# A change to a kernel

A Trainium2 kernel in Tile for eight cores. Each change is traced through the code before it is run; then its result is given, and at the end why.

## The inputs

From the reference program:

~~~python
D_MODEL = 1024
BATCH = 1
SEQ = 512
DEPTH = 1
CHUNK = 64
GDN_HEADS = 4
GDN_DK = 128
GDN_DV = 128
CONV_W = 4
GLA_HEADS = 4
GLA_DK = 64
GLA_DV = 128
GLA_RANK = 16
GLA_NORMALIZER = 16.0
HGRN_HEADS = 4
HGRN_EXPAND = 128
HGRN_DV = 128
LB_FLOOR = 1e-30
N_EXPERTS = 16
N_GROUPS = 4
EXPERTS_PER_GROUP = N_EXPERTS // N_GROUPS
TOP_K = 2
D_FF = 256
ALPHA = (2.0 * DEPTH) ** 0.25
BETA = (8.0 * DEPTH) ** -0.25
LN_EPS = 1e-5
RMS_EPS = 1e-6
GDN_QK = GDN_HEADS * GDN_DK
GDN_V = GDN_HEADS * GDN_DV
GLA_QK = GLA_HEADS * GLA_DK
GLA_V = GLA_HEADS * GLA_DV
HGRN_QK = HGRN_HEADS * HGRN_EXPAND
HGRN_V = HGRN_HEADS * HGRN_DV
SPLIT_SIZES = (GDN_QK, GDN_QK, GDN_V, GDN_HEADS, GDN_HEADS, GDN_V,
               GLA_QK, GLA_QK, GLA_V, GLA_RANK, GLA_V,
               HGRN_QK, HGRN_QK, HGRN_V, HGRN_V,
               D_MODEL, D_MODEL, D_MODEL)
SPLIT_POINTS = tuple(int(v) for v in np.cumsum(SPLIT_SIZES)[:-1])
IN_WIDTH = int(sum(SPLIT_SIZES))
~~~

The reference program's inputs, by name, type and shape, before any split over the cores:

~~~text
x: bfloat16 [1, 512, 1024]
ln0_g: bfloat16 [1024]
ln0_b: bfloat16 [1024]
w_in: bfloat16 [1, 1024, 8728]
gdn_conv: bfloat16 [1, 4, 1536]
gdn_a_log: bfloat16 [1, 4]
gdn_dt_bias: bfloat16 [1, 4]
gdn_norm: bfloat16 [1, 128]
gla_w2: bfloat16 [1, 16, 256]
gla_b2: bfloat16 [1, 256]
gla_norm: bfloat16 [1, 128]
hgrn_lb_logits: bfloat16 [1, 512]
hgrn_norm: bfloat16 [1, 128]
w_br_a: bfloat16 [1, 512, 1024]
w_br_b: bfloat16 [1, 512, 1024]
w_br_c: bfloat16 [1, 512, 1024]
w_out: bfloat16 [1, 1024, 1024]
ln1_g: bfloat16 [1, 1024]
ln1_b: bfloat16 [1, 1024]
w_router: bfloat16 [1024, 16]
router_bias: bfloat16 [16]
w_gate: bfloat16 [1, 16, 1024, 256]
w_up: bfloat16 [1, 16, 1024, 256]
w_down: bfloat16 [1, 16, 256, 1024]
ln2_g: bfloat16 [1, 1024]
ln2_b: bfloat16 [1, 1024]
~~~

## The kernel

This version passes the check below. Parts that the changes do not touch are left out, as marked.

~~~python
from contextlib import contextmanager
import numpy as np
import ml_dtypes
import concourse.bass as bass
from concourse import mybir
BF = mybir.dt.bfloat16
F32 = mybir.dt.float32
ACTF = mybir.ActivationFunctionType
OP = mybir.AluOpType
AX = mybir.AxisListType
ALL = ("core_a", "core_b", "hbm")
G8 = [list(range(8))]
ALPHA = 2.0 ** 0.25
LN_EPS = 1e-5
RMS_EPS = 1e-6
LB_FLOOR = 1e-30
DIAG_CLAMP = 38.0
A_Q, A_K, A_V, A_BETA, A_DT, A_G = 0, 512, 1024, 1536, 1540, 1544
B_Q, B_K, B_V, B_LR, B_G = 2056, 2312, 2568, 3080, 3096
C_Q, C_F, C_I, C_G, M_A = 3608, 4120, 4632, 5144, 5656
def input_shard_spec():
    return {"x": (None, ALL, None), "w_gate": (None, ALL, None, None),
            "w_up": (None, ALL, None, None), "w_down": (None, ALL, None, None)}
def _bf(a):
    return np.asarray(a, dtype=np.float32).astype(ml_dtypes.bfloat16)
def _masks():
    j = np.arange(128)[:, None]
    i = np.arange(128)[None, :]
    ident = (i == j)
    strict = (i > j)
# ... lines 31 to 33 left out
    for s in (16, 32, 64, 128):
        offs.append((i // s == j // s) & (j % s < s // 2) & (i % s >= s // 2))
    d16 = (i >= j) & (i // 16 == j // 16)
    selr = np.zeros((128, 4, 64))
# ... lines 38 to 42 left out
def kernel(tc, ins, outs):
# ... lines 44 to 48 left out
    def enter(c):
        ctx.append(c)
        return c.__enter__()
    P = enter(tc.sbuf_pool(name="sb", bufs=1))
    psum = {}
    pools = [P]
    def sb(shape, dt, name, tag=None):
        return pools[-1].tile(shape, dt, name=name, tag=tag or name)
    def pg(shape, name, dt=F32):
        return psum["g"].tile(shape, dt, name=name, tag="g")
    def pp(shape, name, dt=F32):
        return psum["p"].tile(shape, dt, name=name, tag="p")
    def pq(shape, name, dt=F32):
        return psum["q"].tile(shape, dt, name=name, tag="q")
    @contextmanager
    def scratch(name, g, p, q):
        with tc.sbuf_pool(name="sb" + name, bufs=1) as own, tc.psum_pool(name="pg" + name, bufs=g) as g_, \
                tc.psum_pool(name="pp" + name, bufs=p) as p_, tc.psum_pool(name="pq" + name, bufs=q) as q_:
            pools.append(own)
            psum.update(g=g_, p=p_, q=q_)
            yield
            pools.pop()
    V, S_, T, GP = nc.vector, nc.scalar, nc.tensor, nc.gpsimd
    NOSYNC = mybir.DependencyInfo(mybir.DependencyClass.NoSync, mybir.DependencyReason.DATA)
    SYNC = mybir.DependencyInfo(mybir.DependencyClass.Sync, mybir.DependencyReason.DATA)
    phases = [[] for _ in range(8)]
    heads = {}
    def restart():
        for n in range(8):
            phases[n] = []
        heads.clear()
    def act(out, in_, func, bias=0.0, scale=1.0, ph=1, **kw):
        r = S_.activation(out, in_, func, bias=bias, scale=scale, **kw)
        if ph in heads:
            tc.add_manual_dep(r.ins, heads[ph], NOSYNC, reason="act table order")
        elif ph:
            for n in phases[ph - 1]:
                tc.add_manual_dep(r.ins, n, NOSYNC, reason="act table order")
        phases[ph].append(r.ins.name)
        return r
    def table(name, ph):
        r = S_.preload_act_table_set(name)
        if ph:
            for n in phases[ph - 1]:
                tc.add_manual_dep(r.ins, n, NOSYNC, reason="act table order")
        phases[ph].append(r.ins.name)
        heads[ph] = r.ins.name
    NM = 8
    mk = nc.inline_tensor(_masks(), name="masks")
    id_d = nc.inline_tensor(_bf(np.eye(128)), name="identity")
    selE_d = nc.inline_tensor(_bf(np.repeat(np.eye(16)[:, :, None], 128, axis=2)), name="selE")
    pi = np.arange(128)
    comb = 0.5 * (pi[:, None] % 64 == pi[None, :] % 64)
    triu_d = nc.inline_tensor(np.concatenate([np.triu(np.ones((128, 128))), comb], axis=1).astype(np.float32), name="triu")
    resets = np.ones((128, 512), np.float32)
# ... lines 104 to 107 left out
    S_.dma_start(out=xs[:], in_=ins["x"][0])
    identb_t = sb([128, 128], BF, "identb")
    identb = identb_t[:]
    S_.dma_start(out=identb, in_=id_d[:])
    ln0g = sb([128, 8], BF, "ln0g")
    ln0b = sb([128, 8], BF, "ln0b")
# ... lines 114 to 122 left out
    def M(n):
        return masks[:, n * 128:(n + 1) * 128]
    maskS, m8T, m8, off16, off32, off64, off128, d16 = [M(n) for n in range(NM)]
    selr = masks[:, NM * 128:].rearrange("p (t o) -> p t o", t=4)
    def bc4(m, n=4):
        return m.unsqueeze(1).to_broadcast([128, n, 128])
    snd = sb([128, 6, 512], BF, "snd")
    with tc.psum_pool(name="ppL", bufs=1) as pl:
# ... lines 131 to 133 left out
        ps_wm = pl.tile([128, 512], F32, name="ps_wm", tag="w")
        for _ in range(11):
# ... lines 136 to 146 left out
        def bnstats(x_t, n, name):
            st = sb([64, 2, 6], F32, name + "st")
            for u in range(2):
                V.bn_stats(st[:, u, :], x_t[:, u * 512:(u + 1) * 512])
            mv = sb([64, 2], F32, name + "mv")
            V.bn_aggr(mv[:], st[:])
            return mv
# ... lines 154 to 163 left out
        identf = sb([128, 128], F32, "identf")
        V.tensor_copy(identf[:], identb)
        hTm = P.tile([128, 8, 64], BF, name="hTm", tag="hTm")
        pt0 = pp([128, 8, 64], "pt0", BF)
        for k in range(8):
            T.transpose(pt0[:, k, :], xn0[:, k * 128:(k + 1) * 128], identb[0:64, 0:64])
        for k in range(8):
            if k % 4 < 2:
                V.tensor_scalar(hTm[:, k, :], pt0[:, k, :], g0f[:, k:k + 1], b0f[:, k:k + 1], OP.mult, OP.add)
            else:
                hTm_w = act(hTm[:, k, :], pt0[:, k, :], ACTF.Identity, bias=b0f[:, k:k + 1], scale=g0f[:, k:k + 1], ph=0)
        def after_h(r):
            tc.add_manual_dep(r.ins, hTm_w.ins.name, SYNC, reason="exchange first")
            return r
    hT = sb([128, 8, 8, 64], BF, "hT")
    with tc.collective(replica_groups=G8, shared_outs=[hT[:]], sems=2) as cc:
        for i_ in range(2):
            half = hT[:, :, 4 * i_:4 * i_ + 4, :].rearrange("p r k t -> p r (k t)")
            inc = cc.remote_dma_broadcast_einops(half, hTm[:, 4 * i_:4 * i_ + 4, :].rearrange("p k t -> p (k t)"),
                                                 remote_sem=cc.sems[i_], repeat="R p f -> S p R f")
            cc.wait_inc(cc.sems[i_], inc, acquire=[half])
# ... lines 185 to 217 left out
    def arm_gdn():
        h = pid % 4
        restart()
        W = sb([128, 8, 898], BF, "Wg")
        L_AQ, L_AV, L_AG, L_M, L_BD = 0, 128, 256, 384, 896
# ... lines 223 to 225 left out
        def ldw(loc, off, n):
            return sp.dma_start(out=W[:, :, loc:loc + n], in_=w[:, :, off])
# ... lines 228 to 247 left out
        def proj(ps, loc, ks_, wt_=W):
            for k in ks_:
                T.matmul(ps[:], wt_[:, k, loc:loc + 128], hT[:, :, k, :], start=k == 0, stop=k == 7)
        tg = sb([128, 512], F32, "tg")
        def filler():
            ps_gt = pq([128, 512], "ps_gt")
            for k in range(8):
                proj(ps_gt, L_AG, [k])
# ... lines 256 to 258 left out
            for j in range(4):
                ps_m = pq([128, 512], "ps_m%d" % j)
                for k in range(8):
                    proj(ps_m, L_M + 128 * j, [k])
# ... lines 263 to 268 left out
        def fill(n):
            for _ in range(n):
                next(fillers, None)
        def dwk(u):
            for k in range(4):
                V.tensor_scalar(dw[:, u, k, :], identb, cwf[:, u, k:k + 1], None, OP.mult)
        def convm(u):
            ps_cv = pg([128, 4, 128], "ps_cv%d" % u)
            for c in range(4):
                for k in range(4):
                    T.matmul(ps_cv[:, c, :], xs_[u][:, c * 128 + k:c * 128 + k + 128], dw[:, u, k, :], start=k == 0, stop=k == 3)
            return ps_cv
        def silu2(u, ps_cv):
            th = sb([128, 4, 128], F32, "th%d" % u)
            act(th[:], ps_cv[:], ACTF.Tanh, scale=0.5)
            V.scalar_tensor_tensor(kq2[:, 4 * u:4 * u + 4, :] if u < 2 else v2[:], th[:], 1.0, ps_cv[:], OP.add, OP.mult)
        def bk(t_):
            return t_.unsqueeze(2).to_broadcast([128, 4, 128])
        with tc.manual_schedule(engines={mybir.EngineType.PE, mybir.EngineType.DVE, mybir.EngineType.Activation, mybir.EngineType.Pool}):
            ps_wg = pq([128, 512], "ps_wg")
            for _ in range(16):
                T.matmul(ps_wg[:], wz[:, 0:128], wz[:], start=True, stop=True)
# ... lines 291 to 295 left out
            dwk(0)
            ps_bd = pp([128, 4, 2], "ps_bd")
            ps_k = pg([128, 512], "ps_k")
            def bdm(hk):
                for k in range(4 * hk, 4 * hk + 4):
                    for r in range(8):
                        T.matmul(ps_bd[64 * (r % 2):64 * (r % 2) + 64, r // 2, :], hT[:, r, k, :], W[:, k, L_BD:L_BD + 2],
                                 start=k == 0 and r < 2, stop=k == 7, skip_group_check=True)
# ... lines 304 to 311 left out
            zt = sb([128, 4], F32, "zt")
            V.tensor_scalar(zt[:], bd[:, :, 1], al[:, 1:2], None, OP.add)
            za = sb([128, 4], F32, "za")
            act(za[:], zt[:], ACTF.Abs, ph=0)
# ... lines 316 to 320 left out
            cv_k = convm(0)
            V.tensor_scalar(beta[:], beta[:], 1.0, None, OP.add)
            V.reciprocal(beta[:], beta[:])
            V.scalar_tensor_tensor(za[:], zt[:], 0.0, za[:], OP.max, OP.add)
            gdec = sb([128, 4], F32, "gdec")
            V.tensor_scalar(gdec[:], za[:], expA[:], -1.0, OP.mult, OP.mult)
            ps_c = pp([128, 8], "ps_c")
            T.matmul(ps_c[:, 0:4], triu[:, 0:128], gdec[:], start=True, stop=True)
            T.matmul(ps_c[:, 4:8], ones_f[:], gdec[:], start=True, stop=True)
# ... lines 330 to 333 left out
            for c in range(4):
                V.tensor_scalar(dg[:, c, :], identf[:], cum[:, c:c + 1], None, OP.mult)
            ecum = sb([128, 4], F32, "ecum")
            elast = sb([128, 4], F32, "elast")
# ... lines 338 to 351 left out
            V.reduce_sum(ss[:, 0:4], sq[:, 0:4, :], axis=AX.X)
            V.tensor_scalar(ss[:, 0:4], ss[:, 0:4], 4 * RMS_EPS, None, OP.add)
            GP.tensor_tensor(ss[:, 0:4], ss[:, 0:4], nhalf[:, 0:4], OP.pow)
            cv_q = convm(1)
            ps_v = pp([128, 512], "ps_v")
            proj(ps_v, L_AV, range(8))
            dd = dg
# ... lines 359 to 366 left out
            for c in range(4):
                V.tensor_scalar(kn[:, c, :], kq2[:, c, :], ss[:, c:c + 1], None, OP.mult)
            V.scalar_tensor_tensor(sc[:, 1, :], ss[:, 0:4], -1.0, beta[:], OP.mult, OP.mult)
            for c in range(4):
                V.tensor_scalar(knb[:, c, :], kq2[:, c, :], sc[:, 1, c:c + 1], None, OP.mult)
            def transp4(src, pt):
                for c in range(4):
                    T.transpose(pt[:, c, :], src[:, c, :], identb)
                return pt
            th1 = sb([128, 4, 128], F32, "th1")
# ... lines 377 to 388 left out
            for c in range(4):
                T.matmul(ps_A[:, c, :], knT[:, c, :], knbT[:, c, :], start=True, stop=True)
            def hal(name, tag=None):
                return [sb([128, 2, 128], BF, name + str(u), (tag or name) + str(u))[:] for u in range(2)]
            def mmh(name, *terms):
                ps = pg([128, 2, 128], name)
                for c in range(2):
                    for i, (l, r) in enumerate(terms):
                        lt = l if l is identb else l[:, c, :]
                        rt = r if r is identb else r[:, c, :]
                        T.matmul(ps[:, c, :], lt, rt, start=i == 0, stop=i == len(terms) - 1)
                return ps
            idb2 = identb.unsqueeze(1).to_broadcast([128, 2, 128])
            Pm, PT, PTI, P2, P2T, IP4 = [hal(n) for n in ("Pm", "PT", "PTI", "P2", "P2T", "IP4")]
            X = [hal("X%d" % l, "X%d_" % (l % 2)) for l in range(4)]
            XT = [hal("XT%d" % l, "XT%d_" % (l % 2)) for l in range(5)]
            YT = hal("YT")
            Yl = [hal("Yl%d" % l, "Yl%d_" % (l % 2)) for l in range(4)]
            NT = sb([128, 4, 128], BF, "NT")
# ... lines 408 to 415 left out
            for u in range(2):
                pt_ = pg([128, 2, 128], "pt_P%d" % u, BF)
                for c in range(2):
                    T.transpose(pt_[:, c, :], PT[u][:, c, :], identb)
                S_.copy(Pm[u], pt_[:])
                GP.tensor_tensor(PTI[u], PT[u], idb2, OP.add)
            fill(1)
            noff, noff_t = [], []
            for l, m in enumerate((off16, off32, off64, off128)):
                t_ = sb([128, 4, 128], BF, "noff%d" % l)
                noff_t.append(t_)
                noff.append([t_[:, 0:2, :], t_[:, 2:4, :]])
                if l == 0:
                    GP.tensor_tensor(t_[:], NT[:], bc4(m), OP.mult)
# ... lines 430 to 438 left out
            for u in range(2):
                p2 = mmh("ps_p4", (P2T[u], P2[u]), (identb, identb))
                p1 = mmh("ps_yt", (P2[u], PT[u]), (identb, P2T[u]))
                S_.copy(IP4[u], p2[:])
                V.tensor_tensor(YT[u], p1[:], PTI[u], OP.add)
            cv_v = convm(2)
            for c in range(2, 4):
                act(sq[:, 4 + c, :], kq2[:, 4 + c, :], ACTF.Square, accum_out=ss[:, 4 + c:5 + c])
            V.tensor_scalar(ss[:, 4:8], ss[:, 4:8], 4 * RMS_EPS, None, OP.add)
            for u in range(2):
                p1 = mmh("ps_x", (YT[u], IP4[u]))
                p2 = mmh("ps_xt", (IP4[u], YT[u]))
                S_.copy(X[0][u], p1[:])
# ... lines 452 to 460 left out
            for l in range(4):
                if l == 2:
                    pt_qn = transp4(qn, pp([128, 4, 128], "pt_qn", BF))
                    ps_Q = pp([128, 4, 128], "ps_Q")
                for u in range(2):
                    py = mmh("ps_yl%d" % l, (noff[l][u], X[l][u]))
# ... lines 467 to 473 left out
                if l < 3:
                    for u in range(2):
                        p1 = mmh("ps_xn%d" % l, (XT[l][u], Yl[l][u]), (identb, X[l][u]))
                        S_.copy(X[l + 1][u], p1[:])
                for u in range(2):
                    p2 = mmh("ps_xtn%d" % l, (Yl[l][u], XT[l][u]))
                    V.tensor_tensor(XT[l + 1][u], p2[:], XT[l][u], OP.add)
                if l == 0:
                    V.tensor_scalar(ss[:, 4:8], ss[:, 4:8], 128.0 ** -0.5, None, OP.mult)
                    for c in range(4):
                        V.tensor_scalar(qn[:, c, :], kq2[:, 4 + c, :], ss[:, 4 + c:5 + c], None, OP.mult)
                    GP.tensor_tensor(decI[:], dec[:], bc4(identb), OP.add)
                    V.tensor_scalar(sc[:, 0, :], beta[:], 0.5, None, OP.mult)
                    V.scalar_tensor_tensor(sc[:, 2, :], sc[:, 1, :], -1.0, ecum[:], OP.mult, OP.mult)
                    V.tensor_tensor(sc[:, 3, :], ss[:, 0:4], ektl[:], OP.mult)
# ... lines 489 to 492 left out
                if l == 2:
                    for c in range(4):
                        V.tensor_scalar(vb[:, c, :], v2[:, c, :], sc[:, 0, c:c + 1], None, OP.mult)
                if l == 2:
                    for c in range(4):
# ... lines 498 to 506 left out
            MT = sb([128, 4, 128], BF, "MT")
            GT = sb([128, 4, 128], BF, "GT")
            Sg = sb([128, 4, 128], BF, "Sg")
            def w_(c):
                T.matmul(ps_w[:, c, :], XTf[c], kbe[:, c, :], start=True, stop=True)
            def u_(c):
                T.matmul(ps_u[:, c, :], XTf[c], vb[:, c, :], start=True, stop=True)
# ... lines 514 to 534 left out
            for c in (1, 2, 3):
                T.matmul(ps_G[:, c, :], wt[:, c, :], atT[:, c, :], start=True, stop=True)
            ps_oA = pp([128, 4, 128], "ps_oA")
            fill(1)
            def o_(c):
                T.matmul(ps_oA[:, c, :], ut[:, c, :], atT[:, c, :], start=True, stop=c == 0)
                if c:
                    T.matmul(ps_oA[:, c, :], Sg[:, c, :], GT[:, c, :], start=False, stop=True)
            def Sc_(c):
                ps_Sc = pg([128, 128], "ps_S%d" % c)
                T.matmul(ps_Sc[:], ks[:, c, :], ut[:, c, :], start=True, stop=False)
                T.matmul(ps_Sc[:], MT[:, c, :], Sg[:, c, :], start=False, stop=True)
                V.tensor_copy(Sg[:, c + 1, :], ps_Sc[:])
# ... lines 548 to 561 left out
    def arm_hg():
        h = pid % 4
        restart()
        W = sb([128, 8, 1168], BF, "Wh")
        L_CF, L_LR, L_BQ, L_BK, L_TOK, L_CQ, L_CG, L_BG, L_M = 0, 128, 144, 208, 272, 528, 656, 784, 912
# ... lines 567 to 572 left out
        def ldw(loc, off, n):
            return sp.dma_start(out=W[:, :, loc:loc + n], in_=w[:, :, off])
# ... lines 575 to 594 left out
        def projT(ps, loc, m, wt_=W):
            for k in range(8):
                T.matmul(ps, wt_[:, k, loc:loc + m], hT[:, :, k, :], start=k == 0, stop=k == 7)
# ... lines 598 to 602 left out
        lbm = sb([128, 4], F32, "lbm")
        V.tensor_scalar(lbm[:, 0:1], lb[:, 0:1], LB_FLOOR, None, OP.max)
        V.tensor_scalar(lbm[:, 1:2], lb[:, 0:1], -1.0, 1.0, OP.mult, OP.add)
        qsc = 0.5 * 128.0 ** -0.5
        V.tensor_scalar(lbm[:, 2:3], lb[:, 0:1], qsc, -qsc, OP.mult, OP.add)
        V.tensor_scalar(lbm[:, 3:4], lb[:, 0:1], -qsc, qsc, OP.mult, OP.add)
        ps_f = pp([128, 512], "ps_f")
        projT(ps_f[:], 0, 128, W1)
        Ef = sb([128, 512], F32, "early5")
        act(Ef[:], ps_f[:], ACTF.Exp, scale=-1.0, ph=0)
        V.tensor_scalar(Ef[:], Ef[:], 1e19, None, OP.min)
        L1 = sb([128, 512], F32, "early6")
        sigf = sb([128, 512], F32, "early7")
# ... lines 616 to 618 left out
        act(lgf[:], sigf[:], ACTF.Ln, bias=lbm[:, 0:1], scale=lbm[:, 1:2], ph=0)
        ps_lr = pp([16, 512], "ps_lr")
        projT(ps_lr[:], L_LR, 16)
        lrT = sb([16, 512], BF, "lrT")
        S_.copy(lrT[:], ps_lr[:])
        b2f = sb([128, 1], F32, "b2f")
        V.tensor_copy(b2f[:], b2[:])
        ps_l = pp([128, 256], "ps_l")
        for u in range(2):
            T.matmul(ps_l[64 * u:64 * u + 64, :], w2[:], lrT[:, 256 * u:256 * u + 256], start=True, stop=True)
# ... lines 629 to 639 left out
        for x_ in range(2):
            ps_ti = pq([128, 512], "ps_ti%d" % x_)
            projT(ps_ti[:], L_TOK + 128 * x_, 128)
            vT = sb([128, 512], BF, "vT%d" % x_)
            S_.copy(vT[:], ps_ti[:])
            ps_t = pp([128, 4, 128], "ps_t%d" % x_, BF)
            for c in range(4):
                T.transpose(ps_t[:, c, :], vT[:, c * 128:(c + 1) * 128], identb)
            V.tensor_copy(vtok[:, x_], ps_t[:])
        def diag_attn(nm, width, lg, lscale, qb, kb, vcol, stacked, z6, slot):
            n = width
            EN = V if stacked else GP
# ... lines 652 to 654 left out
            D = sb([128, n], F32, nm + "D16")
# ... lines 656 to 666 left out
            for li, sz in enumerate((128, 64, 32)):
                ko, qo = z6[:, 2 * li, :], z6[:, 2 * li + 1, :]
                hf = sz // 2
                Dl = sb([128, n], F32, nm + "Dl%d" % sz)
                cb = cumt[:].rearrange("p (b s) -> p b s", s=sz)
                db = Dl[:].rearrange("p (b s) -> p b s", s=sz)
                nb = n // sz
                mid = cb[:, :, hf - 1:hf].to_broadcast([128, nb, hf])
                EN.tensor_tensor(db[:, :, 0:hf], mid, cb[:, :, 0:hf], OP.subtract)
                EN.tensor_tensor(db[:, :, hf:sz], cb[:, :, hf:sz], mid, OP.subtract)
                el = sb([128, n], BF, nm + "el%d" % sz)
                act(el[:], Dl[:], ACTF.Exp, scale=lscale)
                eb = el[:].rearrange("p (b s) -> p b s", s=sz)
                V.tensor_tensor(ko.rearrange("p (b s) -> p b s", s=sz)[:, :, 0:hf], eb[:, :, 0:hf],
                                kb[:].rearrange("p (b s) -> p b s", s=sz)[:, :, 0:hf], OP.mult)
                V.tensor_tensor(qo.rearrange("p (b s) -> p b s", s=sz)[:, :, hf:sz], eb[:, :, hf:sz],
                                qb[:].rearrange("p (b s) -> p b s", s=sz)[:, :, hf:sz], OP.mult)
                kos.append(ko)
                qos.append(qo)
            eq = sb([128, n], BF, nm+"eq")
            act(eq[:], cumt[:], ACTF.Exp, scale=lscale)
# ... lines 688 to 697 left out
            def sl(t_, c, a=0, b=128):
                if stacked:
                    return t_[64 * (c // 2):64 * (c // 2) + 64, (c % 2) * 128 + a:(c % 2) * 128 + b]
                return t_[:, c * 128 + a:c * 128 + b]
# ... lines 702 to 704 left out
            for u, cs in enumerate(groups):
                ps_D = pp([128, ng, 128], nm + "psD%d" % u)
                ps_O = pp([128, ng, 128], nm + "psO%d" % u)
                for i, c in enumerate(cs):
                    T.matmul(ps_D[:, i, :], sl(en, c), sl(ep, c), start=True, stop=True)
                for i, c in enumerate(cs):
                    T.matmul(ps_O[:, i, :], sl(kos[0], c), sl(qos[0], c), start=True, stop=False, skip_group_check=True)
                    for b in range(2):
                        T.matmul(ps_O[64 * b:64 * b + 64, i, 64 * b:64 * b + 64], sl(kos[1], c, 64 * b, 64 * b + 64),
                                 sl(qos[1], c, 64 * b, 64 * b + 64), start=False, stop=False, skip_group_check=True)
                    for b in range(4):
                        T.matmul(ps_O[32 * b:32 * b + 32, i, 32 * b:32 * b + 32], sl(kos[2], c, 32 * b, 32 * b + 32),
                                 sl(qos[2], c, 32 * b, 32 * b + 32), start=False, stop=b == 3, skip_group_check=True)
                Au = At[:, cs[0]:cs[0] + ng, :]
                V.tensor_tensor(Au, ps_D[:], bc4(d16, ng), OP.mult)
                V.tensor_tensor(Au, ps_O[:], Au, OP.add)
            dk = 64 if stacked else 128
            pt_k = pp([128, 4, dk], nm + "ptk", BF)
            kst = sb([128, 4, dk], BF, nm + "kst")
            if stacked:
                for u in range(2):
                    T.transpose(pt_k[:, 2 * u:2 * u + 2, :].rearrange("p a b -> p (a b)"), ek[:, u * 128:(u + 1) * 128], identb)
                S_.copy(kst[:].rearrange("p (hh cc) d -> p cc hh d", hh=2), pt_k[:].rearrange("p (cc hh) d -> p cc hh d", cc=2))
            else:
                for c in range(4):
                    T.transpose(pt_k[:, c, :], ek[:, c * 128:(c + 1) * 128], identb)
                S_.copy(kst[:], pt_k[:])
            vv = vtok[:, vcol]
            ps_U = pp([128, 3, 128], nm + "psU")
            Sf = sb([128, 4, 128], F32, nm + "Sf")
            Sb = sb([128, 4, 128], BF, nm + "Sb")
            def part(c):
                return slice(64 * (c // 2), 64 * (c // 2) + 64) if stacked else slice(0, 128)
            for c in range(3):
                T.matmul(ps_U[part(c), c, :], kst[:, c, :], vv[:, c, :], start=True, stop=True)
            V.tensor_copy(Sb[part(1), 1, :], ps_U[part(0), 0, :])
            V.tensor_copy(Sf[part(0), 1, :], ps_U[part(0), 0, :])
            for c in (1, 2):
                dlc = dl[part(c), (c % 2 if stacked else c):(c % 2 if stacked else c) + 1]
                V.scalar_tensor_tensor(Sf[part(c), c + 1, :], Sf[part(c), c, :], dlc, ps_U[part(c), c, :], OP.mult, OP.add)
                V.tensor_copy(Sb[part(c + 1), c + 1, :], Sf[part(c), c + 1, :])
                if stacked and c == 1:
                    V.tensor_copy(Sf[part(2), 2, :], Sf[part(1), 2, :])
            for u, cs in enumerate(groups):
                ps_o = pp([128, ng, 128], nm + "pso%d" % u)
                for i, c in enumerate(cs):
                    T.matmul(ps_o[:, i, :], vv[:, c, :], At[:, c, :], start=True, stop=c == 0)
                    if c:
                        T.matmul(ps_o[:, i, :], Sb[part(c), c, :], sl(qi, c), start=False, stop=True)
                S_.copy(snd[:, slot, cs[0] * 128:(cs[0] + ng) * 128], ps_o[:].rearrange("p c i -> p (c i)"))
        ps_cq = pq([128, 512], "ps_cq")
        projT(ps_cq[:], L_CQ, 128)
        thq = sb([128, 512], F32, "thq")
        act(thq[:], ps_cq[:], ACTF.Tanh, scale=0.5)
        cqb = sb([128, 512], BF, "cqb")
        V.scalar_tensor_tensor(cqb[:], thq[:], 1.0, ps_cq[:], OP.add, OP.mult)
        kcb = sb([128, 512], BF, "kcb")
        GP.tensor_scalar(kcb[:], sigf[:], lbm[:, 2:3], lbm[:, 3:4], OP.mult, OP.add)
        diag_attn("c", 512, lgf, 1.0, cqb, kcb, 0, False, zc, 0)
        ps_bq = pq([128, 256], "ps_bq")
        ps_bk = pq([128, 256], "ps_bk")
        for ps, loc in ((ps_bq, L_BQ), (ps_bk, L_BK)):
            for u in range(2):
                for k in range(8):
                    T.matmul(ps[64 * u:64 * u + 64, :], W[:, k, loc:loc + 64], hT[:, 4 * u:4 * u + 4, k, :], start=k == 0, stop=k == 7)
        bqb = sb([128, 256], BF, "bqb")
        bkb = sb([128, 256], BF, "bkb")
        S_.mul(bqb[:], ps_bq[:], 0.125)
        S_.copy(bkb[:], ps_bk[:])
        diag_attn("b", 256, la, 1.0 / 16.0, bqb, bkb, 1, True, zb, 2)
        for u, loc in enumerate((L_CG, L_BG)):
            ps_gt = pq([128, 512], "ps_gt%d" % u)
            projT(ps_gt[:], loc, 128)
            tg = sb([128, 512], F32, "tg%d" % u)
            act(tg[:], ps_gt[:], ACTF.Tanh, scale=0.5)
            V.scalar_tensor_tensor(snd[:, 1 + 2 * u, :], tg[:], 1.0, ps_gt[:], OP.add, OP.mult)
        for j in range(2):
            ps_m = pq([128, 512], "ps_m%d" % j)
            projT(ps_m[:], L_M + 128 * j, 128)
            act(snd[:, 4 + j, :], ps_m[:], ACTF.Tanh, scale=0.5)
        load2()
    with tc.If(sel_arm < 4) as cmp:
        with scratch("G", 5, 1, 2):
            arm_gdn()
    with cmp.Else():
        with scratch("H", 1, 4, 3):
            arm_hg()
    tc.no_sync_barrier()
    tc_scr = scratch("T", 4, 2, 2)
    enter(tc_scr)
    rcv = sb([128, 8, 6, 64], BF, "rcv")
    with tc.collective(replica_groups=G8, shared_outs=[rcv[:]], sems=3) as cc:
        for i_, slots in enumerate(((0, 2), (1, 3), (4, 5))):
            inc = 0
            for j in slots:
                inc += cc.remote_dma_broadcast_einops(rcv[:, :, j, :], snd[:, j, :].rearrange("p (s t) -> p s t", s=8),
                                                      remote_sem=cc.sems[i_], rearrange="R p S t -> S p R t")
            cc.wait_inc(cc.sems[i_], inc, acquire=[rcv[:, :, j, :] for j in slots])
    restart()
    table("natural_log_exp_and_others", 2)
    GP.tensor_scalar(gnh[:], gn[:], 0.25 / ALPHA, None, OP.mult)
    ones_b = sb([128, 128], BF, "ones_b")
    GP.memset(ones_b[:], 1.0)
    yb = sb([128, 8, 64], BF, "yb")
    with tc.manual_schedule(engines={mybir.EngineType.PE, mybir.EngineType.DVE, mybir.EngineType.Activation}):
        sq = sb([128, 12, 64], BF, "sq3")
        rr = sb([128, 12, 64], BF, "rr3")
        z = sb([128, 12, 64], BF, "z3")
        lr_ = sb([128, 12, 64], F32, "lnr")
        ps_wa = pq([128, 512], "ps_wa")
        for _ in range(9):
            T.matmul(ps_wa[:], identb, hTm[:].rearrange("p k t -> p (k t)"), start=True, stop=True)
        grp = [(slice(0, 4), slice(0, 4), 0), (slice(4, 8), slice(4, 8), 0), (slice(8, 12), slice(4, 8), 2)]
        ps_s = []
        for x_, (o, r, sl) in enumerate(grp):
            sq_w = V.tensor_tensor(sq[:, o, :], rcv[:, r, sl, :], rcv[:, r, sl, :], OP.mult)
            if x_ < 2:
                r_ = sp.dma_start(out=wd[:, 2 * x_:2 * x_ + 2, :], in_=ins["w_down"][0, x_].rearrange("(f p) n -> p f n", p=128))
                tc.add_manual_dep(r_.ins, sq_w.ins.name, SYNC, reason="exchange first")
            ps_s.append((pp if x_ < 2 else pq)([128, 4, 64], "ps_s%d" % x_))
            T.matmul(ps_s[x_][:], ones_b[:], sq[:, o, :], start=True, stop=True)
        def ln_(x_):
            act(lr_[:, grp[x_][0], :], ps_s[x_][:], ACTF.Ln, bias=epsr[:], scale=1.0 / 128.0, ph=2)
        def ex_(x_):
            act(rr[:, grp[x_][0], :], lr_[:, grp[x_][0], :], ACTF.Exp, scale=-0.5, ph=2)
        ln_(0)
        ex_(0)
        ln_(1)
        ln_(2)
        ex_(1)
        ex_(2)
        for x_, (o, r, sl) in enumerate(grp):
            V.scalar_tensor_tensor(z[:, o, :], rcv[:, r, sl, :], gnh[:, x_:x_ + 1], rcv[:, r, sl + 1, :], OP.mult, OP.mult)
        for x_, (o, r, sl) in enumerate(grp):
            V.tensor_tensor(z[:, o, :], z[:, o, :], rr[:, o, :], OP.mult)
        acc = None
        for x_ in range(3):
            yx = sb([128, 8, 64], F32, "yx%d" % x_) if x_ < 2 else yb
            tmp = yx if x_ == 0 else sb([128, 8, 64], F32, "ytmp%d" % x_)
            for u in range(2):
                ps_b = pg([128, 4, 64], "ps_b%d%d" % (x_, u))
                for dc in range(4):
                    for f in range(4):
                        T.matmul(ps_b[:, dc, :], wbr[:, x_, f, (4 * u + dc) * 128:(4 * u + dc + 1) * 128], z[:, 4 * x_ + f, :], start=f == 0, stop=f == 3)
                q = slice(4 * u, 4 * u + 4)
                if x_ == 1:
                    V.scalar_tensor_tensor(tmp[:, q, :].rearrange("p (r j) t -> p r j t", j=2), rcv[:, 4 + 2 * u:6 + 2 * u, 4:6, :], 1.0,
                                           ps_b[:].rearrange("p (r j) t -> p r j t", j=2), OP.add, OP.mult)
                else:
                    V.scalar_tensor_tensor(tmp[:, q, :], rcv[:, x_ + u, 2:6, :], 1.0, ps_b[:], OP.add, OP.mult)
                if x_:
                    (GP if x_ == 1 else V).tensor_tensor(yx[:, q, :], tmp[:, q, :], acc[:, q, :], OP.add)
            acc = yx
        ps_x1 = pp([128, 512], "ps_x1")
        for u in range(2):
            for kk in range(4):
                T.matmul(ps_x1[64 * u:64 * u + 64, kk * 128:(kk + 1) * 128], hTm[:, 4 * u + kk, :], identb, start=kk == 0, stop=False, skip_group_check=True)
        for k in range(8):
            for u in range(2):
                T.matmul(ps_x1[64 * u:64 * u + 64, :], yb[:, k, :], wo[:, k, u * 512:(u + 1) * 512], start=False, stop=k == 7, skip_group_check=True)
        def ln_stats(ps_x, name, ph):
            st = sb([128, 6], F32, name + "st")
            V.bn_stats(st[:], ps_x[:])
            mv = sb([128, 2], F32, name + "mv")
            V.bn_aggr(mv[:], st[:])
            V.scalar_tensor_tensor(mv[:, 1:2], mv[:, 0:1], mv[:, 0:1], mv[:, 1:2], OP.mult, OP.add)
            ps_m = pp([128, 2], name + "psm")
            T.matmul(ps_m[:], triu[:, 128:256], mv[:], start=True, stop=True)
            mo = sb([128, 3], F32, name + "mo")
            V.tensor_copy(mo[:, 0:2], ps_m[:])
            V.scalar_tensor_tensor(mo[:, 2:3], mo[:, 0:1], mo[:, 0:1], mo[:, 1:2], OP.mult, OP.subtract)
            act(mo[:, 2:3], mo[:, 2:3], ACTF.Ln, bias=epsa[:], scale=-1.0, ph=ph)
            act(mo[:, 2:3], mo[:, 2:3], ACTF.Exp, scale=-0.5, ph=ph)
            return mo
        mo1 = ln_stats(ps_x1, "ln1", 2)
        table("exp_and_others", 3)
        xn1 = sb([128, 512], BF, "xn1")
        V.tensor_scalar(xn1[:], ps_x1[:], mo1[:, 0:1], mo1[:, 2:3], OP.subtract, OP.mult)
        l1f = sb([128, 2, 8], F32, "l1f")
        V.tensor_copy(l1f[:], ln1c[:])
        pt1 = pp([128, 4, 128], "pt1", BF)
        for kk in range(4):
            T.transpose(pt1[:, kk, :], xn1[:, kk * 128:(kk + 1) * 128], identb)
        h1m = sb([128, 2, 8, 32], BF, "h1m")
        pt1v = pt1[:].rearrange("p kk (u hf t) -> p hf u kk t", u=2, hf=2)
        h1T = wbr[:, 0].rearrange("p f n -> p (f n)").rearrange("p (hf r k t) -> p hf r k t", hf=2, r=8, k=8)
        cAll = sb([16, 8, 64], BF, "cAll")
        for hf in range(2):
            a_ = sb([128, 2, 4, 32], F32, "aff1%d" % hf)
            V.tensor_tensor(a_[:], pt1v[:, hf], l1f[:, 0, :].rearrange("p (u kk) -> p u kk", u=2).unsqueeze(3).to_broadcast([128, 2, 4, 32]), OP.mult)
            V.tensor_tensor(h1m[:, hf], a_[:].rearrange("p u kk t -> p (u kk) t"), l1f[:, 1, :].unsqueeze(2).to_broadcast([128, 8, 32]), OP.add)
        cb = sb([128, 2, 8, 64], BF, "cb")
        hm = sb([128, 4, 4, 8, 16], BF, "hm")
        rY = [wbr[:, 1, t, :] for t in range(4)]
        sY = [wbr[:, 2, t, :] for t in range(4)]
        def gu_mm(hf, j):
            e, f = j // 2, j % 2
            p1 = pg([128, 8, 32], "ps_1%d%d" % (hf, j))
            p2 = pg([128, 8, 32], "ps_2%d%d" % (hf, j))
            for k in range(8):
                T.matmul(p1[:], wg[:, e, k, f * 128:(f + 1) * 128], h1T[:, hf, :, k, :], start=k == 0, stop=k == 7)
            for k in range(8):
                T.matmul(p2[:], wu[:, e, k, f * 128:(f + 1) * 128], h1T[:, hf, :, k, :], start=k == 0, stop=k == 7)
            return p1, p2
        def gu_act(hf, j, p1, p2):
            e = j // 2
            tt = sb([128, 8, 32], F32, "mt%d" % (j % 2))
            act(tt[:], p1[:], ACTF.Tanh, scale=0.5, ph=3)
            sg = sb([128, 8, 32], BF, "ms%d" % (j % 2))
            V.scalar_tensor_tensor(sg[:], tt[:], 1.0, p1[:], OP.add, OP.mult)
            hr = sb([128, 8, 32], BF, "mh%d" % (j % 2))
            V.tensor_tensor(hr[:], sg[:], p2[:], OP.mult)
            def scale():
                V.tensor_tensor(hm[:, j, 2 * hf:2 * hf + 2].rearrange("p t r q -> p r t q"), hr[:].rearrange("p r (t q) -> p r t q", t=2),
                                cb[:, e, :, 32 * hf:32 * hf + 32].rearrange("p r (t q) -> p r t q", t=2), OP.mult)
            return scale
        def combine_cast():
            for e in range(2):
                ps_cb = pq([128, 512], "ps_cb%d" % e)
                T.matmul(ps_cb[:], selE[:, e, :], cAll[:].rearrange("p r t -> p (r t)"), start=True, stop=True)
                S_.copy(cb[:, e].rearrange("p r t -> p (r t)"), ps_cb[:])
        def down(t):
            for u in range(2):
                ps_y = pp([128, 512], "ps_y%d%d" % (t, u))
                for j in range(4):
                    T.matmul(ps_y[:], hm[:, j, t].rearrange("p r q -> p (r q)"), wd[:, j, u * 512:(u + 1) * 512], start=j == 0, stop=j == 3)
                (S_.copy if u == 0 else V.tensor_copy)(sY[t][:, u * 512:(u + 1) * 512], ps_y[:])
        def sum_res():
            for u in range(2):
                for kk in range(4):
                    for hf in range(2):
                        T.matmul(ps_x2[64 * u + 32 * hf:64 * u + 32 * hf + 32, kk * 128:(kk + 1) * 128], h1m[:, hf, 4 * u + kk, :], identb,
                                 start=kk == 0, stop=False, skip_group_check=True)
        def sum_in(t):
            for u in range(2):
                T.matmul(ps_x2[64 * u:64 * u + 64, :], selr[:, t, :], rY[t][:, u * 512:(u + 1) * 512], start=False, stop=t == 3, skip_group_check=True)
        with tc.collective(replica_groups=G8, shared_outs=[h1T, cAll[:]], sems=3) as cc:
            for hf in range(2):
                inc = cc.remote_dma_broadcast_einops(h1T[:, hf].rearrange("p r k t -> p r (k t)"), h1m[:, hf].rearrange("p k t -> p (k t)"),
                                                     remote_sem=cc.sems[hf], repeat="R p f -> S p R f")
                cc.wait_inc(cc.sems[hf], inc, acquire=[h1T[:, hf]])
            ps_r = pp([64, 16], "ps_r")
            for hf in range(2):
                for k in range(8):
                    T.matmul(ps_r[32 * hf:32 * hf + 32, :], h1m[:, hf, k, :], wr[:, k, :], start=k == 0, stop=k == 7, skip_group_check=True)
            scs = sb([64, 16], F32, "scs")
            act(scs[:], ps_r[:], ACTF.Tanh, scale=0.5, ph=3)
            V.tensor_scalar(scs[:], scs[:], 0.5, 0.5, OP.mult, OP.add)
            sel = sb([64, 4, 4], F32, "sel")
            V.tensor_tensor(sel[:].rearrange("p a b -> p (a b)"), scs[:], rb[:], OP.add)
            mx = sb([64, 4, 2], F32, "mx")
            mn = sb([64, 4, 2], F32, "mn")
            V.tensor_tensor(mx[:], sel[:, :, 0:2], sel[:, :, 2:4], OP.max)
            V.tensor_tensor(mn[:], sel[:, :, 0:2], sel[:, :, 2:4], OP.min)
            t4 = sb([64, 5, 4], F32, "t4")
            V.tensor_tensor(t4[:, 0, :], mx[:, :, 0], mx[:, :, 1], OP.max)
            V.tensor_tensor(t4[:, 1, :], mx[:, :, 0], mx[:, :, 1], OP.min)
            V.tensor_tensor(t4[:, 2, :], mn[:, :, 0], mn[:, :, 1], OP.max)
            V.tensor_tensor(t4[:, 1, :], t4[:, 1, :], t4[:, 2, :], OP.max)
            V.tensor_tensor(t4[:, 3, :], t4[:, 0, :], t4[:, 1, :], OP.add)
            gm = sb([64, 1], F32, "gm")
            V.reduce_max(gm[:], t4[:, 3, :], axis=AX.X)
            V.tensor_scalar(t4[:, 4, :], t4[:, 3, :], gm[:], None, OP.is_ge)
            emask = sb([64, 4, 4], F32, "emask")
            V.tensor_tensor(emask[:], sel[:], t4[:, 1, :].unsqueeze(2).to_broadcast([64, 4, 4]), OP.is_ge)
            V.tensor_tensor(emask[:], emask[:], t4[:, 4, :].unsqueeze(2).to_broadcast([64, 4, 4]), OP.mult)
            cmb = sb([64, 16], F32, "cmb")
            V.tensor_tensor(cmb[:], emask[:].rearrange("p a b -> p (a b)"), scs[:], OP.mult)
            wsum = sb([64, 1], F32, "wsum")
            V.reduce_sum(wsum[:], cmb[:], axis=AX.X)
            V.reciprocal(wsum[:], wsum[:])
            cmbb = sb([64, 16], BF, "cmbb")
            V.tensor_scalar(cmbb[:], cmb[:], wsum[:], 0.5 / ALPHA, OP.mult, OP.mult)
            ps_w2 = pp([128, 512], "ps_warm")
            for _ in range(4):
                T.matmul(ps_w2[:], xn1[:, 0:128], xn1[:], start=True, stop=True)
            pend = [gu_mm(0, 0)]
            pt_c = pp([16, 64], "pt_c", BF)
            T.transpose(pt_c[:], cmbb[:], identb[0:64, 0:64])
            cmT = sb([16, 64], BF, "cmT")
            V.tensor_copy(cmT[:], pt_c[:])
            inc = cc.remote_dma_broadcast_einops(cAll[:], cmT[:], remote_sem=cc.sems[2], repeat="R p f -> S p R f")
            cc.wait_inc(cc.sems[2], inc, acquire=[cAll[:]])
        pend.append(gu_mm(0, 1))
        sc0 = gu_act(0, 0, *pend[0])
        sc1 = gu_act(0, 1, *pend[1])
        pend.append(gu_mm(0, 2))
        combine_cast()
        ps_x2 = pq([128, 512], "ps_x2")
        sc0()
        sc1()
        pend.append(gu_mm(0, 3))
        gu_act(0, 2, *pend[2])()
        sum_res()
        gu_act(0, 3, *pend[3])()
        with tc.collective(replica_groups=G8, shared_outs=[wbr[:, 1]], sems=4) as cc:
            def piece(t):
                down(t)
                inc = cc.remote_dma_broadcast_einops(rY[t], sY[t], remote_sem=cc.sems[t], rearrange="R (S p) c -> S (R p) c")
                cc.wait_inc(cc.sems[t], inc, acquire=[rY[t]])
            pend = [gu_mm(1, 0)]
            piece(0)
            gu_act(1, 0, *pend[0])()
            piece(1)
            for j in range(1, 4):
                pend.append(gu_mm(1, j))
                gu_act(1, j, *pend[j])()
                if j > 1:
                    sum_in(j - 2)
            table("natural_log_exp_and_others", 4)
            piece(2)
            piece(3)
            sum_in(2)
            sum_in(3)
        mo2 = ln_stats(ps_x2, "ln2", 4)
        xg = sb([128, 512], F32, "xg")
        fin = sb([128, 2, 256], BF, "fin")
        fv = wo[:, 0:4, :].rearrange("p a b -> p (a b)").rearrange("p (q r n) -> p q r n", q=2, r=8)
        for q in range(2):
            V.scalar_tensor_tensor(xg[:, 256 * q:256 * q + 256], ps_x2[:, 256 * q:256 * q + 256], mo2[:, 0:1], ln2r[:, 0, 256 * q:256 * q + 256], OP.subtract, OP.mult)
        with tc.collective(replica_groups=G8, shared_outs=[fv], sems=2) as cc:
            for q in range(2):
                V.scalar_tensor_tensor(fin[:, q, :], xg[:, 256 * q:256 * q + 256], mo2[:, 2:3], ln2r[:, 1, 256 * q:256 * q + 256], OP.mult, OP.add)
                inc = cc.remote_dma_broadcast_einops(fv[:, q], fin[:, q, :], remote_sem=cc.sems[q], repeat="R p f -> S p R f")
                cc.wait_inc(cc.sems[q], inc, acquire=[fv[:, q]])
        for q in range(2):
            for u in range(2):
                (sp if u == 0 else S_).dma_start(out=outs[0][0].rearrange("(r t) (u q n) -> u q t r n", r=8, u=2, q=2)[u, q], in_=fv[64 * u:64 * u + 64, q])
    for c in reversed(ctx):
        c.__exit__(None, None, None)
~~~

## The check

Each version is built for the chip and then run in the instruction-level simulator with its race detector on. The run must end, and the outputs must be finite and agree with the reference within bounds. A version can fail by a data race, a semaphore race, a deadlock, NaN or inf, wrong values, a read of memory that it has not written, or a refusal by the build. The simulator fills memory that was never written with NaN and refuses most reads of bytes that still belong to an earlier tile. Tile gives a tile its slot at its first write; tiles of one tag take their slots in the order in which the code first writes them, while other ready work may be reordered; a deadlock over slots is found when the kernel is built.

## Change 1, to the kernel above

~~~diff
--- before.py
+++ after.py
@@ -862,7 +862,11 @@
         for k in range(8):
             for u in range(2):
                 T.matmul(ps_x1[64 * u:64 * u + 64, :], yb[:, k, :], wo[:, k, u * 512:(u + 1) * 512], start=False, stop=k == 7, skip_group_check=True)
-        def ln_stats(ps_x, name, ph):
+        def warm(n):
+            ps_w1 = pq([128, 512], "ps_w1")
+            for _ in range(n):
+                T.matmul(ps_w1[:], identb, hTm[:].rearrange("p k t -> p (k t)"), start=True, stop=True)
+        def ln_stats(ps_x, name, ph, warm_=None):
             st = sb([128, 6], F32, name + "st")
             V.bn_stats(st[:], ps_x[:])
             mv = sb([128, 2], F32, name + "mv")
@@ -870,13 +874,16 @@
             V.scalar_tensor_tensor(mv[:, 1:2], mv[:, 0:1], mv[:, 0:1], mv[:, 1:2], OP.mult, OP.add)
             ps_m = pp([128, 2], name + "psm")
             T.matmul(ps_m[:], triu[:, 128:256], mv[:], start=True, stop=True)
+            if warm_ is not None:
+                warm_()
             mo = sb([128, 3], F32, name + "mo")
             V.tensor_copy(mo[:, 0:2], ps_m[:])
             V.scalar_tensor_tensor(mo[:, 2:3], mo[:, 0:1], mo[:, 0:1], mo[:, 1:2], OP.mult, OP.subtract)
             act(mo[:, 2:3], mo[:, 2:3], ACTF.Ln, bias=epsa[:], scale=-1.0, ph=ph)
             act(mo[:, 2:3], mo[:, 2:3], ACTF.Exp, scale=-0.5, ph=ph)
             return mo
-        mo1 = ln_stats(ps_x1, "ln1", 2)
+        warm(5)
+        mo1 = ln_stats(ps_x1, "ln1", 2, lambda: warm(7))
         table("exp_and_others", 3)
         xn1 = sb([128, 512], BF, "xn1")
         V.tensor_scalar(xn1[:], ps_x1[:], mo1[:, 0:1], mo1[:, 2:3], OP.subtract, OP.mult)
@@ -885,6 +892,7 @@
         pt1 = pp([128, 4, 128], "pt1", BF)
         for kk in range(4):
             T.transpose(pt1[:, kk, :], xn1[:, kk * 128:(kk + 1) * 128], identb)
+        warm(3)
         h1m = sb([128, 2, 8, 32], BF, "h1m")
         pt1v = pt1[:].rearrange("p kk (u hf t) -> p hf u kk t", u=2, hf=2)
         h1T = wbr[:, 0].rearrange("p f n -> p (f n)").rearrange("p (hf r k t) -> p hf r k t", hf=2, r=8, k=8)
@@ -897,12 +905,14 @@
         hm = sb([128, 4, 4, 8, 16], BF, "hm")
         rY = [wbr[:, 1, t, :] for t in range(4)]
         sY = [wbr[:, 2, t, :] for t in range(4)]
-        def gu_mm(hf, j):
+        def gu_mm(hf, j, mid=None):
             e, f = j // 2, j % 2
             p1 = pg([128, 8, 32], "ps_1%d%d" % (hf, j))
             p2 = pg([128, 8, 32], "ps_2%d%d" % (hf, j))
             for k in range(8):
                 T.matmul(p1[:], wg[:, e, k, f * 128:(f + 1) * 128], h1T[:, hf, :, k, :], start=k == 0, stop=k == 7)
+            if mid is not None:
+                mid()
             for k in range(8):
                 T.matmul(p2[:], wu[:, e, k, f * 128:(f + 1) * 128], h1T[:, hf, :, k, :], start=k == 0, stop=k == 7)
             return p1, p2
@@ -975,17 +985,14 @@
             V.reciprocal(wsum[:], wsum[:])
             cmbb = sb([64, 16], BF, "cmbb")
             V.tensor_scalar(cmbb[:], cmb[:], wsum[:], 0.5 / ALPHA, OP.mult, OP.mult)
-            ps_w2 = pp([128, 512], "ps_warm")
-            for _ in range(4):
-                T.matmul(ps_w2[:], xn1[:, 0:128], xn1[:], start=True, stop=True)
+            warm(5)
+            pt_c = pp([16, 64], "pt_c", BF)
             pend = [gu_mm(0, 0)]
-            pt_c = pp([16, 64], "pt_c", BF)
-            T.transpose(pt_c[:], cmbb[:], identb[0:64, 0:64])
+            pend.append(gu_mm(0, 1, lambda: T.transpose(pt_c[:], cmbb[:], identb[0:64, 0:64])))
             cmT = sb([16, 64], BF, "cmT")
             V.tensor_copy(cmT[:], pt_c[:])
             inc = cc.remote_dma_broadcast_einops(cAll[:], cmT[:], remote_sem=cc.sems[2], repeat="R p f -> S p R f")
             cc.wait_inc(cc.sems[2], inc, acquire=[cAll[:]])
-        pend.append(gu_mm(0, 1))
         sc0 = gu_act(0, 0, *pend[0])
         sc1 = gu_act(0, 1, *pend[1])
         pend.append(gu_mm(0, 2))
~~~

### Trace

1. The diff, hunk by hunk.
 - Hunk 1 defines `warm(n)`: one `pq` tile `ps_w1` [128, 512] F32 (2048 bytes per partition) and n matmuls of `identb` on `hTm`. `ln_stats` gains `warm_=None`.
 - Hunk 2 calls `warm_()` after the `ps_m` matmul. `warm(5)` precedes `mo1`, whose call passes `lambda: warm(7)`.
 - Hunk 3 puts `warm(3)` after the four `pt1` transposes.
 - Hunk 4 gives `gu_mm` a `mid` callback between the `p1` and `p2` loops.
 - Hunk 5 drops `ps_warm` (tag p) and its four matmuls and adds `warm(5)`. The `pt_c` transpose moves into `gu_mm(0, 1)`, which now lies inside the collective.

2. Operands of `warm`. `identb` is [128, 128] bf16 in SBUF, and `hTm` flattened is 8*64 = 512 columns on 128 partitions. The output of 512 fp32 is exactly one 2 KiB bank, the limit the Trainium skill's PSUM page gives for one matmul. `hTm` is written by the `V.tensor_scalar` and `act(hTm[:, k, :]...)` loop, k = 0..7, with every column of each k covered. It lies in `P`, the pool that spans the kernel, and no printed line writes it later. The `ps_x1` residual reads `hTm[:, 4 * u + kk, :]` just before, so the data is live at that point. All operands are legal and written.

3. Slots of tag q, `scratch("T", 4, 2, 2)`, two buffers. First writes in order: `ps_wa`, `ps_s2`, `ps_w1` (5), `ps_w1` (7), `ps_w1` (3), `ps_w1` (5), `ps_cb0`, `ps_cb1`, `ps_x2`. Does any warm tile need a slot whose holder is freed only later on PE?
 - The first `ps_w1` takes the slot of `ps_wa`, whose only accessors are nine earlier PE matmuls.
 - The second can take the slot of `ps_s2`, whose reader is the Ln of `ln_(2)`; that act precedes `z`, `yb` and `ps_x1` in the code and waits on nothing later.
 - The remaining warm tiles follow warm tiles whose accessors are all earlier PE instructions.
 - `ps_cb0` and `ps_cb1` follow the last two warm tiles. `ps_x2` is written in `sum_res`, after `S_.copy` has read `ps_cb0`, and is the only long-lived q tile. No `warm` call comes after it, because `mo2 = ln_stats(ps_x2, "ln2", 4)` leaves `warm_` at None.
 So each wait points backwards in PE order.

4. Does a tile that is written and never read disturb anything? Each warm matmul has `start=True, stop=True`, so it clears the bits of its own bank and overwrites. The skill's PSUM page says that `first_mm` clears the bits of the whole bank on the quadrants the matmul writes; every PSUM tile here is padded to its own bank, 4 + 2 + 2 = 8 banks. `ps_x1` has finished accumulating (`stop=k == 7`) and sits in a p bank, so it would be untouched in either case. The next user of the slot is ordered by Tile through the release.

5. Slots of tag p, two buffers, with `ps_warm` gone: `ps_s0` 0, `ps_s1` 1, `ps_x1` 0, `ln1psm` 1, `pt1` 1, `ps_r` 0, `pt_c` 1, `ps_y00` 0, and so on.
 - `ln1psm` is freed by `V.tensor_copy(mo[:, 0:2], ps_m[:])`. On PE only the seven warm matmuls stand between that matmul and the `pt1` transposes, and they do not wait for the copy.
 - `ps_r` needs `ps_x1` released by the `xn1` write, which precedes the transposes.
 - `pt_c` needs `pt1` released by the two `aff1` multiplies; each precedes its half of `h1m`, and the `ps_r` matmuls, ahead of `pt_c` on PE, need both halves anyway. Its tile() call moved, but the slot is given at first write, and no other p tile is written between.
 There is no circular wait here.

6. Slots of tag g, four buffers. The six `ps_b` tiles take 0, 1, 2, 3, 0, 1. Then `p1`, `p2` of (0,0) take 2 and 3, and those of (0,1) take 0 and 1. Slots 0 and 1 were last `ps_b20` and `ps_b21`, read by the V instruction that makes `tmp` for `x_ == 2`, long before. The pair (0,2) needs slots 2 and 3, freed by `gu_act(0, 0, ...)`, which is still written before `pend.append(gu_mm(0, 2))`. The four live tiles exactly fill four slots.

7. The moved transpose. PE order is now: 8 matmuls `p1`(0,0), 8 of `p2`(0,0), 8 of `p1`(0,1), the transpose, 8 of `p2`(0,1). Is an accumulation group open when the transpose runs? For `p1` the k = 7 matmul has stopped, and `p2` starts afterwards at k = 0. A transpose clears its bank's bits, but `pt_c` has a p bank. The transpose reads `cmbb`, written on V before, and `identb[0:64, 0:64]`; its output [16, 64] is BF like its input. The lambda closes over `pt_c` and `cmbb`, both bound before `gu_mm(0, 1, ...)` runs.

8. Deadlock between cores? The transpose, and so the `cAll` broadcast, now waits for `p1` of (0,1), which reads `h1T[:, 0]`. `gu_mm(0, 0)` already read that half ahead of the transpose in the old order. Each core broadcasts both `h1m` halves without needing `cAll` or any `gu_mm`. Only `combine_cast` reads `cAll`, after the block. On DVE, `V.tensor_copy(cmT[:], pt_c[:])` precedes the V work of `gu_act(0, 0)`, and the transpose it waits for does not depend on that work. The wait graph is a chain.

9. Early read of `h1T` by `gu_mm(0, 1)`. It reads only hf = 0, covered by `cc.wait_inc(cc.sems[0], inc, acquire=[h1T[:, hf]])`, written above it in the same block. The next collective's target is `wbr[:, 1]`, whereas `h1T` is `wbr[:, 0]`, so no peer overwrites what the moved matmuls read. The semaphores and their increments are unchanged: `sems=3`, one per broadcast.

10. Names and indices: `pend` is [(0,0), (0,1)] before `gu_act(0, 1, *pend[1])`, then (0,2) and (0,3) follow as 2 and 3. In the second loop `gu_mm(1, j)` leaves `mid` None. The removed matmuls fed only `ps_warm`, which nothing read; no wait went with them.

11. The activation phases, the tables and every SBUF tile are unaltered, so values should be unchanged. The riskiest new access is `gu_mm(0, 1)` reading `h1T[:, 0]` inside the block with the transpose in its middle; the `acquire=[h1T[:, hf]]` wait and `stop=k == 7` close it. The left-out `_masks`, `diag_attn`, `filler` and `load2` text does not decide any step. The forecast is a pass.

Verdict before the run: it passes the check (chance of passing: 94 in 100).

### Result

The version passed the check.

## Why change 1 passed

A near version deadlocked:

~~~text
concourse.bass_interp.DeadlockException: Deadlock detected!
Tile ln1psm_1596 (needed by I-1597, InstMatmult from kernel.py::876) is waiting for a slot of tag 'p' of pool 'ppT' (bufs=2); all of that tag's slots are held by ps_w1_1585, ps_x1_1560.
If the tiles on a line above must be live at the same time, raise bufs= for their tag or give some of them another tag.
Core 0, ins I-1598, InstMatmult from kernel.py::868 deadlocked waiting for instruction I-1597, InstMatmult from kernel.py::876 to start in instruction I-1598
Core 0, ins I-1599, InstMatmult from kernel.py::868 deadlocked waiting for instruction I-1598, InstMatmult from kernel.py::868 to start in instruction I-1599
[cut]
~~~

From that version to this one:

~~~diff
--- before.py
+++ after.py
@@ -863,6 +863,6 @@
             for u in range(2):
                 T.matmul(ps_x1[64 * u:64 * u + 64, :], yb[:, k, :], wo[:, k, u * 512:(u + 1) * 512], start=False, stop=k == 7, skip_group_check=True)
-        ps_w1 = pp([128, 512], "ps_w1")
         def warm(n):
+            ps_w1 = pq([128, 512], "ps_w1")
             for _ in range(n):
                 T.matmul(ps_w1[:], identb, hTm[:].rearrange("p k t -> p (k t)"), start=True, stop=True)
~~~

The change could most easily have broken in the PSUM slots of the tail pool, `scratch("T", 4, 2, 2)`: two buffers each for tags p and q. `warm(5)` runs while `ps_x1` is live, since `V.tensor_scalar(xn1[:], ps_x1[:], ...)` reads it later, and `ln1psm` must be first written between the two. The line that keeps this right is `ps_w1 = pq([128, 512], "ps_w1")` inside `warm`. Each call takes a fresh q tile, whose last access is that call's final matmul, so the slot comes back in PE order; `ps_x1` and `ln1psm` then fill p exactly.

The near version had one `ps_w1 = pp([128, 512], "ps_w1")` outside `warm`. That tile stays live until the last `warm` call, the `warm(5)` before `pt_c`. Its message says so: `ln1psm_1596` waits for tag 'p' of pool 'ppT', held by `ps_w1_1585, ps_x1_1560`. `ps_w1` is freed only after later warm matmuls, which the manual schedule puts behind the `ps_m` matmul; `ps_x1` is freed by `xn1`, which needs `mo1` from that same matmul. The rule, that a tile holds its slot until its last accessor, comes from the message and the Tile build.

On a chip. No chip run of this version is shown, and a pass in the simulator leaves that open.

The trace in hindsight. Steps 3 and 5 decided it: together they count the q and p slots and find every wait pointing backwards on PE. Step 3 names the release of `ps_w1` by its own PE matmuls, and step 5 has p holding only `ps_x1` and `ln1psm`; the near version's message confirms that a third live p tile there locks up.

The result settles the doubts of steps 6 to 9 for the build and simulator: the g slots, the transpose inside `gu_mm(0, 1)`, the `cAll` broadcast behind it and the early read of `h1T[:, 0]`. Step 11 ranks that read as riskiest; the near version shows the slot choice of `ps_w1` was the tighter place. No step rested on left-out lines.

To carry over. When filler matmuls are added under a fixed PE order, count the live tiles of their tag at each call, and check whether one tile shared by several calls keeps its slot across the first write of another tile of that tag.
